# A change to a kernel

A Trainium2 kernel in Tile. Each change is traced through the code before it is run; then its result is given, and at the end why.

## The inputs

From the reference program:

~~~python
D_MODEL = 1024
BATCH = 1
SEQ = 512
DEPTH = 1
N_HEADS = 16
HEAD_DIM = 64
N_KV = 4
HPG = N_HEADS // N_KV
ATTN_DIM = N_HEADS * HEAD_DIM
KV_DIM = N_KV * HEAD_DIM
CMP_BLOCK = 32
CMP_STRIDE = 16
CMP_HIDDEN = 256
SEL_BLOCK = 64
N_SEL = 16
WINDOW = 512
Q_BLOCK = 128
FORCE_BONUS = 1e4
LRU_WIDTH = 1024
LRU_BLOCKS = 16
LRU_BW = LRU_WIDTH // LRU_BLOCKS
CONV_W = 4
LRU_C = 8.0
D_FF = -(-8 * D_MODEL // 768) * 256
IN_DIM = ATTN_DIM + 6 * KV_DIM + 3 * N_HEADS + 2 * LRU_WIDTH + 2 * D_MODEL
EPS = 1e-6
kernel_name = "hybrid_nsa_rglru_gated_block"
~~~

The reference program's inputs, by name, type and shape:

~~~text
x: float32 [1, 512, 1024]
norm1_g: float32 [1, 1024]
w_in: float32 [1, 1024, 6704]
q_norm_g: float32 [1, 64]
k_norm_g: float32 [1, 3, 64]
cmp_pos_k: float32 [1, 32, 64]
cmp_w1_k: float32 [1, 32, 64, 256]
cmp_b1_k: float32 [1, 256]
cmp_w2_k: float32 [1, 256, 64]
cmp_b2_k: float32 [1, 64]
cmp_pos_v: float32 [1, 32, 64]
cmp_w1_v: float32 [1, 32, 64, 256]
cmp_b1_v: float32 [1, 256]
cmp_w2_v: float32 [1, 256, 64]
cmp_b2_v: float32 [1, 64]
conv_w: float32 [1, 4, 1, 1024]
conv_b: float32 [1, 1024]
lru_wa: float32 [1, 16, 64, 64]
lru_ba: float32 [1, 1024]
lru_wi: float32 [1, 16, 64, 64]
lru_bi: float32 [1, 1024]
lru_lambda: float32 [1, 1024]
w_o_attn: float32 [1, 1024, 1024]
w_o_lru: float32 [1, 1024, 1024]
w_out: float32 [1, 1024, 1024]
norm2_g: float32 [1, 1024]
w_gate: float32 [1, 1024, 2816]
w_up: float32 [1, 1024, 2816]
w_down: float32 [1, 2816, 1024]
~~~

## The kernel

This version passes the check below. Parts that the changes do not touch are left out, as marked.

~~~python
import math
from contextlib import ExitStack
import concourse.bass as bass
import concourse.tile as tile
from concourse import mybir
from concourse._compat import with_exitstack
from concourse.masks import make_identity
F32 = mybir.dt.float32
F32R = mybir.dt.float32r
I32 = mybir.dt.int32
AF = mybir.ActivationFunctionType
OP = mybir.AluOpType
# ... lines 13 to 15 left out
P = 128
T = 512
D = 1024
NT = T // P
KT = D // P
NH = 16
NKV = 4
HD = 64
FF = 2816
FT = FF // P
NCMP = 31
# ... lines 27 to 30 left out
C_LRUX = 2608
C_LRUG = 3632
C_MERGE = 4656
V_N1, V_N2, V_CW, V_CB, V_BA, V_BI, V_LAM, V_QG, V_KG, V_PK, V_PV = (
    0, 8, 16, 48, 56, 64, 72, 80, 81, 84, 100)
NVEC = 116
def cm(name, c0):
    return ("cols", name, ((c0, c0 + P),), 0, KT)
def cols(name, ranges, k0, nk):
    return ("cols", name, ranges, k0, nk)
K_COLS = ((1536, 1792), (2048, 2304))
# ... lines 42 to 49 stand in the diff
    L += [("diag", "lru_wa"), ("diag", "lru_wi"), cm("w_in", C_LRUX + P)]
    for c in range(2, 8):
        L += [cm("w_in", C_LRUG + P * c), cm("w_in", C_LRUX + P * c)]
    L += [("w2",)]
    L += [cm("w_in", 1024 + P * c) for c in range(4)]
    for c in range(N_EARLY):
        L += [cm("w_in", C_MERGE + P * c)]
        L += [("w1", "cmp_w1_" + "kv"[j // 4], j % 4) for j in w1_after(c)]
    L += [cols("w_in", K_COLS, 2 * c, 2) for c in range(4)]
    for h in range(2):
        L += [cols("w_in", ((512 * h, 512 * h + 512),), 2 * c, 2) for c in range(4)]
    L += [cols("w_in", V_COLS, 4 * c, 4) for c in range(2)]
    L += [cols("w_in", VG_COLS, 3 * c, min(3, 8 - 3 * c)) for c in range(3)]
    L += [cm("w_in", C_MERGE + P * c) for c in range(N_EARLY, 16)]
    L += [cm("w_o_lru", P * c) for c in range(8)]
    L += [cm("w_o_attn", P * c) for c in range(8)]
    L += [cols("w_out", ((0, D),), k, 1) for k in range(KT)]
# ... lines 67 to 73 stand in the diff
        return key[4] * sum(b - a for a, b in key[2])
    return 256 if key[0] == "w2" else 1024
@with_exitstack
def hybrid_block_kernel(ctx: ExitStack, tc: tile.TileContext, x: bass.AP, wpk: bass.AP,
                        vecs: bass.AP, rows: bass.AP, out: bass.AP):
    nc = tc.nc
    act, dve, pool, pe = nc.scalar, nc.vector, nc.gpsimd, nc.tensor
    ctx.enter_context(tc.manual_schedule())
    def open_pool(**kw):
        es = ExitStack()
        return es.enter_context(tc.tile_pool(reuse_waits="tile", **kw)), es
    def f(ap):
        return ap.bitcast(F32)
    const, _ = open_pool(name="const", bufs=1)
    ctx.enter_context(_)
    dram = ctx.enter_context(tc.tile_pool(name="spill", bufs=1, space=DRAM))
    hpool, _ = open_pool(name="hpool", bufs=16)
    ctx.enter_context(_)
    keys = weight_chunks()
    offs, o = [], 0
    for key in keys:
        offs.append(o)
        o += P * chunk_cols(key)
    class Weights:
# ... lines 98 to 103 stand in the diff
        def load(self, upto):
            while self.loaded <= min(upto, self.last):
                i = self.loaded
                n = chunk_cols(keys[i])
                pool_ = self.raws[i % len(self.raws)]
                raw = pool_.tile([P, 1024], F32, tag="raw", name="raw", bufs=self.raws.count(pool_))
                nc.sync.dma_start(raw[:, :n], bass.AP(tensor=wpk.tensor, offset=wpk.offset + offs[i],
                                                      ap=[[n, P], [1, n]]))
                self.raw[i] = raw[:, :n]
                self.loaded += 1
        def cut_steps(self, upto, on_hi=None, on_lo=None, n_steps=1):
            while self.cut_ <= min(upto, self.stop - 1, self.last):
# ... lines 116 to 122 stand in the diff
                    hi = pool_.tile([P, 1024], F32R, tag="hi", name="whi")[:, :n]
                    lo = pool_.tile([P, 1024], F32R, tag="lo", name="wlo")[:, :n]
                raw = self.raw.pop(i)
                self.parts[i] = (hi, lo)
                self.cut_ += 1
                for c in range(n_steps):
                    sl = slice(c * n // n_steps, (c + 1) * n // n_steps)
                    (on_hi or act.copy)(hi[:, sl], raw[:, sl])
                    yield
                    eng = on_lo or self.los[i % len(self.los)]
                    eng.tensor_tensor(out=lo[:, sl], in0=raw[:, sl], in1=f(hi[:, sl]), op=OP.subtract)
                    yield
        def cut(self, upto, **kw):
            for _ in self.cut_steps(upto, **kw):
                pass
        def get(self, key, k, ahead=1):
            i = self.used
            assert keys[i] == key, (keys[i], key)
            self.used += 1
            self.cut(i + ahead)
            self.load(i + ahead + self.depth)
            hi, lo = self.parts.pop(i)
            return [w.rearrange("p (k c) -> p k c", k=k) for w in (hi, lo)]
    W = Weights()
    def split(hi, lo, src):
        act.copy(hi, src)
        dve.tensor_tensor(out=lo, in0=src, in1=f(hi), op=OP.subtract)
    def split_scaled(hi, lo, src, g):
        act.activation(hi, src, AF.Copy, scale=g)
        dve.scalar_tensor_tensor(lo, src, g, f(hi), op0=OP.mult, op1=OP.subtract)
    def mm3(acc, a, b, start, stop):
        ah, al = a
        bh, bl = b
        pe.matmul(acc, lhsT=ah, rhs=bh, start=start, stop=False)
        pe.matmul(acc, lhsT=ah, rhs=bl, start=False, stop=False)
        pe.matmul(acc, lhsT=al, rhs=bh, start=False, stop=stop)
    def rsqrt_col(y, ss, scale, pool_, v0=None, w0=-0.5 * EPS):
        w = pool_.tile([P, 1], F32, tag="rcw", name="rcw")
        a = pool_.tile([P, 1], F32, tag="rca", name="rca")
        act.activation(a, ss, AF.Sqrt, bias=eps if v0 is None else v0, scale=scale)
# ... lines 163 to 166 left out
    def rsqrt(y, ss, scale, n, pool_):
        v = pool_.tile([P, n], F32, tag="rsv", name="rsv")
        a = pool_.tile([P, n], F32, tag="rsa", name="rsa")
        act.activation(a, ss, AF.Sqrt, bias=eps, scale=scale)
# ... lines 171 to 175 left out
    def square_sum(src, dump, pool_):
        ss = pool_.tile([P, 1], F32, tag="nss", name="nss")
        act.activation(dump, src, AF.Square, accum_out=ss)
        return ss
    ps, ps_es = open_pool(name="ps", bufs=1, space=PSUM)
    PS = {"dense": 4, "s": 2, "t": 2}
    def bank(tag):
        return ps.tile([P, 512], F32, tag=tag, name="ps_" + tag, bufs=PS[tag])
    lru, lru_es = open_pool(name="lru", bufs=1)
    stage2, _ = open_pool(name="stage2", bufs=2, side="right")
    ctx.enter_context(_)
    stage, stage_es = open_pool(name="stage", bufs=3, side="right")
    five = (stage2, stage, stage, stage2, stage)
    W.stage(five, (stage2, stage2, lru), (dve,), 3)
    xa, xa_es = open_pool(name="xa", bufs=2, side="right")
    xs = [xa.tile([P, D], F32, tag="x", name="xt", bufs=4) for _ in range(NT)]
    vec = const.tile([P, NVEC], F32, name="vec")
# ... lines 193 to 197 left out
    nc.sync.dma_start(vec, vecs)
    W.load(0)
    load_x(2)
    W.load(1)
# ... lines 202 to 215 left out
    xn = lru.tile([P, NT, D], F32, tag="m", name="xn")
# ... lines 217 to 220 left out
    def norm1_t(h, k):
        sl = slice(2 * h * P, 2 * h * P + 2 * P)
        pt = bank("t" if k % 2 else "s")[:, :2 * P]
# ... lines 224 to 226 left out
    def mm_cm(acc, w, acts, sl=slice(0, T), between=None):
        wh, wl = w
# ... lines 229 to 234 left out
        acc = bank(tag)
# ... lines 236 to 245 left out
    def lru_consts():
        dve.tensor_scalar(qg, vec[:, V_QG:V_QG + 1], HD ** -0.5, None, op0=OP.mult)
        lam = vec[:, V_LAM:V_LAM + 8]
        e, s, s2, pz = [const.tile([P, 8], F32, name=f"lam{i}") for i in range(4)]
        dve.tensor_scalar(e, lam, -1.0, None, op0=OP.mult)
        dve.tensor_tensor(out=e, in0=e, in1=lam, op=OP.min)
        act.activation(e, e, AF.Sigmoid, bias=tail)
# ... lines 253 to 269 left out
    live = {}
# ... lines 271 to 278 left out
        live[c] = xc
# ... lines 280 to 282 left out
        live[c] = (live[c], xch, xcl)
# ... lines 284 to 288 left out
        live[c] = (xc, pr, pi)
# ... lines 290 to 299 left out
        act.activation(r, pr, AF.Sigmoid, bias=vec[:, V_BA + c:V_BA + c + 1])
        act.activation(t_, r, AF.Tanh, scale=c4[:, c:c + 1])
        act.activation(e1, r, AF.Sigmoid, bias=tail, scale=c8[:, c:c + 1])
        act.activation(i, pi, AF.Sigmoid, bias=vec[:, V_BI + c:V_BI + c + 1])
# ... lines 304 to 314 left out
    def lru_scan(c):
        dve.tensor_tensor(out=tv[:, c, :], in0=tv[:, c, :], in1=mv[:, c, :], op=OP.mult)
        dve.tensor_tensor_scan(mv[:, c, :], av[:, c, :], tv[:, c, :], 0.0, op0=OP.mult, op1=OP.add)
    def lru_outs(*cs):
        outs = []
        for c in cs:
            lr, hi = lt(F32R), lt(F32R)
# ... lines 322 to 324 left out
        for c, lr, hi in outs:
            dve.tensor_tensor(out=lr, in0=f(lr), in1=f(hi), op=OP.subtract)
            for i, m in enumerate((hi, lr)):
                pool.dma_start(lru_d[c, i], f(m))
    lo_half, hi_half = slice(0, 2 * P), slice(2 * P, T)
    acc3 = [bank("dense") for _ in range(3)]
    def step(u, sl, *ks):
        wh, wl = first[u]
        for k in ks:
            mm3(acc3[u][:, sl], (wh[:, k, :], wl[:, k, :]), [m[:, sl] for m in hT[k]], k == 0, k == KT - 1)
    norm1_rows(0)
    norm1_rows(1)
    W.cut(0, on_lo=pool)
    for k in range(KT):
        norm1_t(0, k)
    first = [W.get(cm("w_in", C_LRUG), KT, ahead=0)]
    W.cut(1)
    norm1_rows(2)
    first.append(W.get(cm("w_in", C_LRUX), KT, ahead=0))
    norm1_rows(3)
    W.cut(2)
    W.cut(3, on_lo=pool)
    first.append(W.get(cm("w_in", C_LRUG + P), KT, ahead=0))
# ... lines 348 to 356 left out
    W.cut(4)
# ... lines 358 to 360 left out
    wa = W.get(("diag", "lru_wa"), 8, ahead=0)
    wi = W.get(("diag", "lru_wi"), 8, ahead=1)
    act.copy(gg[:, 0, :], acc3[0])
    lru_conv(0, acc3[1])
    accx = proj_cm(cm("w_in", C_LRUX + P), ahead=1)
    lru_parts(0)
    lru_gates(0)
    for _ in consts:
        pass
    act.copy(gg[:, 1, :], acc3[2])
    for c in range(2, 8):
        accg = proj_cm(cm("w_in", C_LRUG + P * c), ahead=1)
        lru_coeffs(c - 2)
        lru_conv(c - 1, accx)
        accx = proj_cm(cm("w_in", C_LRUX + P * c), ahead=1)
        lru_parts(c - 1)
        if c == 7:
            W.cut(W.used + 1)
        lru_gates(c - 1)
        act.copy(gg[:, c, :], accg)
        if c == 5:
            lru_roots(0, 2)
        elif c == 7:
            lru_roots(4)
        for j in {6: (0, 1), 7: (2, 3)}.get(c, ()):
            lru_scan(j)
        if c == 3:
            pool.iota(dm, pattern=[[-1, 512]], base=384, channel_multiplier=1,
                      allow_small_or_imprecise_dtypes=True)
            pool.iota(cd, pattern=[[P, NT], [-16, 32]], base=-31, channel_multiplier=1,
# ... lines 391 to 396 left out
    xa_es.close()
    bc, bc_es = open_pool(name="bc", bufs=2, side="right")
    bc2, bc2_es = open_pool(name="bc2", bufs=2, side="right")
    kvp = bc2.tile([P, 2, NKV, 256], F32, name="kvp", bufs=1)
    rowt = bc.tile([P, 640], F32, name="rowt", bufs=1)
    nc.sync.dma_start(rowt, rows[:, :640])
    def kv_evac(j, acc, copy):
        for gg2 in range(2):
            for par in range(2):
                o_ = kvp[par * 64:par * 64 + 64, j // 2, 2 * (j % 2) + gg2, :]
                i_ = acc[gg2 * 64:gg2 * 64 + 64, :].rearrange("p (u e) -> p u e", e=2)[:, :, par]
                copy(o_, i_)
    w2 = W.get(("w2",), 4, ahead=2)
    acck = [proj_cm(cm("w_in", 1024), ahead=2)]
# ... lines 411 to 414 left out
    acck.append(proj_cm(cm("w_in", 1024 + P), ahead=2))
    lru_gates(7)
    kv_evac(0, acck[0], act.copy)
    lru_scan(4)
    acck.append(proj_cm(cm("w_in", 1024 + 2 * P), ahead=2))
    kv_evac(1, acck[1], act.copy)
    lru_coeffs(7)
    def merge_gate(c, pool_, acc, **kw):
        mt = pool_.tile([P, T], F32, tag="mt", name="mt", **kw) if pool_ else lt()
        act.activation(mt, acc, AF.Tanh, scale=0.5)
        (nc.sync if pool_ else pool).dma_start(mg_d[c], mt)
    shifted = bc2.tile([P, 8, NKV, 32], F32, name="shifted", bufs=1)
    pool.memset(shifted[:, :, :, NCMP:], 0.0)
    blk = {}
    def blocks_add(kv, v):
        pos = vec[:, (V_PK, V_PV)[kv] + 8 * v:(V_PK, V_PV)[kv] + 8 * v + 8]
        dve.tensor_tensor(out=shifted[:, :, :, :NCMP],
                          in0=kvp[:, kv].rearrange("p g (n j) -> p j g n", j=8)[:, :, :, v:v + NCMP],
                          in1=pos[:, :, None, None].to_broadcast([P, 8, NKV, NCMP]), op=OP.add)
    def blocks_split(kv, v):
        blk[kv, v] = hi, lo = [bc2.tile([P, 8, P], F32R, tag="blk" + m, name="blk" + m) for m in "hl"]
        split(hi, lo, shifted.rearrange("p j g n -> p j (g n)"))
    def hidden_gelu(kv, hid):
        hx = hxt[:, 256 * kv:256 * kv + 256]
        hu = bc.tile([P, 256], F32, tag="hu", name="hu", bufs=1)
        dve.tensor_tensor(out=hx, in0=hid, in1=rowt[:, 256 * kv:256 * kv + 256], op=OP.add)
        dve.tensor_tensor(out=hu, in0=hx, in1=hx, op=OP.mult)
        dve.tensor_scalar(hu, hu, 0.044715, 1.0, op0=OP.mult, op1=OP.add)
        dve.tensor_tensor(out=hu, in0=hu, in1=hx, op=OP.mult)
# ... lines 444 to 446 left out
    def hidden_t(hx):
        pt = bank("t")[:, :256]
# ... lines 449 to 451 left out
        hl = bc.tile([P, 256], F32R, tag="hl", name="hl", bufs=1)
        split_scaled(hh, hl, pt, 0.5)
        return hh, hl
    def second_layer(kv, hp):
        pc = bank("t")[:, :HD]
        for j in range(2):
            mm3(pc, [m[:, j * P:(j + 1) * P] for m in hp], [m[:, 2 * kv + j, :] for m in w2], j == 0, j == 1)
        kc = bc.tile([P, HD], F32, tag="kc", name="kc")
        dve.tensor_tensor(out=kc, in0=pc, in1=rowt[:, 512 + HD * kv:512 + HD * (kv + 1)], op=OP.add)
# ... lines 461 to 469 left out
    def cmp_keys_t(kc2):
        pt = bank("t")[:, :P]
        pe.transpose(pt, kc2, ident)
        spots = [m[:, 96:].rearrange("p (g n) -> p g n", n=P)[:, :, :32] for m in kpad]
        split_scaled(*spots, pt.rearrange("p (g n) -> p g n", n=32),
                     vec[:, V_KG:V_KG + 1])
    def cmp_values(kc):
        vc = bc.tile([P, P], F32R, tag="vc", name="vc", bufs=1)
        split(vc[:, :HD], vc[:, HD:], kc)
        return vc
    def cmp_values_place(vc):
        for h in range(NH):
            g_, i_ = divmod(h, 4)
            pool.tensor_copy(vcx[32 * i_:32 * i_ + 32, h, :], f(vc[32 * g_:32 * g_ + 32, :]))
    hid = [None, None]
    blocks_add(0, 0)
    blocks_split(0, 0)
    acck.append(proj_cm(cm("w_in", 1024 + 3 * P), ahead=2))
    lru_scan(5)
    kv_evac(2, acck[2], act.copy)
    acc = None
    for c in range(N_EARLY):
        prev, acc = acc, proj_cm(cm("w_in", C_MERGE + P * c), ahead=2)
        if c == 5:
            lru_outs(6, 7)
        if c:
            merge_gate(c - 1, None, prev)
        if c == 0:
            kv_evac(3, acck[3], act.copy)
            blocks_add(0, 1)
            blocks_split(0, 1)
        if c in (2, 4):
            blocks_split(1, c // 2 - 1)
        for n in w1_after(c):
            kv, cc = divmod(n, 4)
            wh, wl = W.get(("w1", "cmp_w1_" + "kv"[kv], cc), 4, ahead=int(n in (7, w1_after(c)[-1])))
            if cc == 0:
                hid[kv] = bank("s")[:, :256]
            for jj in range(4):
                mm3(hid[kv], [m[:, 4 * (n % 2) + jj, :] for m in blk[kv, cc // 2]],
                    [w[:, jj, :] for w in (wh, wl)], cc == 0 and jj == 0, cc == 3 and jj == 3)
        W.cut(W.used + 1)
        W.load(W.used + 4)
        if c == 3:
            W.stage(five, (stage2, stage2), (dve,))
        if c == 0:
            lru_roots(6)
        if c in (1, 3):
            blocks_add(1, c // 2)
        if c in (1, 2):
            for j in (4 * c - 4, 4 * c - 2):
                act.activation(gg[:, j:j + 2, :], gg[:, j:j + 2, :], AF.Gelu_apprx_tanh)
        if 2 <= c < 5:
            lru_outs(2 * c - 4, 2 * c - 3)
        if c in (1, 2):
            lru_scan(5 + c)
        if c == 5:
            merge_gate(5, None, acc)
            hxt = bc.tile([P, 512], F32, tag="hx", name="hx", bufs=1)
            hxs = [hidden_gelu(kv, hid[kv]) for kv in range(2)]
            lru_es.close()
            vpool, v_es = open_pool(name="vpool", bufs=1)
            kpool, k_es = open_pool(name="kpool", bufs=16)
            vst = vpool.tile([P, 2, NT, NKV, P], F32R, name="vst")
            vcx = vpool.tile([P, NH, P], F32R, name="vcx")
            kpad = [vpool.tile([P, 96 + NKV * P], F32R, name=f"kpad{i}") for i in range(2)]
            gates = vpool.tile([P, NT, 48], F32, name="gates")
            gcmp = vpool.tile([P, NT, NH], F32, name="gcmp")
            for m in (vcx, *kpad):
                pool.memset(f(m), 0.0)
    bc2_es.close()
    qpool, q_es = open_pool(name="qpool", bufs=16)
    bt, bt_es = open_pool(name="bt", bufs=2, side="right")
    def tm_keys(ranges, step):
        return [cols("w_in", ranges, k, min(step, KT - k)) for k in range(0, KT, step)]
    def square_rows(src):
        ss = bt.tile([P, NT, 8], F32, tag="hss", name="hss")
        for t in range(NT):
            sq = bc.tile([P, 512], F32, tag="hx", name="sq", bufs=1)
            act.activation(sq, src[:, t, :], AF.Square)
            dve.tensor_reduce(ss[:, t, :], sq.rearrange("p (h d) -> p h d", d=HD), AX.X, OP.add)
        box["ss"] = ss
    def scale_rows(src):
        y = bt.tile([P, NT * 8], F32, tag="hsy", name="hsy")
        rsqrt(y, box["ss"].rearrange("p t h -> p (t h)"), 1.0 / HD, NT * 8, bt)
        for t in range(NT):
            v = src[:, t, :].rearrange("p (h d) -> p h d", d=HD)
            dve.tensor_tensor(out=v, in0=v, in1=y[:, 8 * t:8 * t + 8, None].to_broadcast([P, 8, HD]),
                              op=OP.mult)
    def pair_transpose(src, c):
        pt = bank("t")
        for t in range(NT):
            pe.transpose(pt[:, t * P:(t + 1) * P], src[:, t, c * P:(c + 1) * P], ident)
        return pt
    kst, qst = {}, {}
    def key_stacks(kn, c):
        br, gp2 = divmod(c, 2)
        gain = vec[:, V_KG + 1 + br:V_KG + 2 + br]
        pt = pair_transpose(kn, c)
        rows_ = [(slice(r0, r0 + HD), slice(HD - r0, P - r0)) for r0 in (0, HD)]
        stacks = [[kpool.tile([P, T], F32R, tag="k", name="k" + m) for m in "hl"] for _ in rows_]
        for (_, kl), (_, other) in zip(stacks, rows_):
            pool.memset(f(kl[other]), 0.0)
        for (kh, _), (r, _) in zip(stacks, rows_):
            act.activation(kh[r], pt[r], AF.Copy, scale=gain[r])
        for (kh, kl), (r, _) in zip(stacks, rows_):
            dve.scalar_tensor_tensor(kl[r], pt[r], gain[r], f(kh[r]), op0=OP.mult, op1=OP.subtract)
        for i, ((kh, kl), (r, other)) in enumerate(zip(stacks, rows_)):
            dve.tensor_copy(kh[other], f(kh[r]))
            kst[br, 2 * gp2 + i] = (kh, kl)
    def query_stacks(qn, c, h0):
        pt = pair_transpose(qn, c)
        todo = []
        for p0 in (0, HD):
            h = h0 + 2 * c + p0 // HD
            r0 = HD * (h // 4 % 2)
            src, r, other = slice(p0, p0 + HD), slice(r0, r0 + HD), slice(HD - r0, P - r0)
            q = qst[h] = qpool.tile([P, T], F32R, tag="q", name="q")
            act.activation(q[r], pt[src], AF.Copy, scale=qg[src])
            todo.append((q, src, r, other))
        for q, src, r, other in todo:
            dve.scalar_tensor_tensor(q[other], pt[src], qg[src], f(q[r]), op0=OP.mult, op1=OP.subtract)
    def value_stacks(br, t, acc):
        src = acc[:, :256].rearrange("p (g d) -> p g d", d=HD)
        split(vst[:, br, t, :, :HD], vst[:, br, t, :, HD:], src)
    cycle = ["dense"] * 4 + ["s"] * 2
    n_acc = 0
    def proj_tm(ranges, step, n, between):
        nonlocal n_acc
        accs = []
        for _ in range(NT):
            accs.append(bank(cycle[n_acc % 6])[:, :n])
            n_acc += 1
        k = 0
        for c, key in enumerate(tm_keys(ranges, step)):
            w = W.get(key, key[4], ahead=2)
            for t, acc in enumerate(accs):
                for kk in range(key[4]):
                    mm3(acc, [m[:, t * P:(t + 1) * P] for m in hT[k + kk]], [m[:, kk, :] for m in w],
                        k + kk == 0, k + kk == KT - 1)
# ... lines 610 to 613 left out
    W.stop = keys.index(cm("w_in", C_MERGE + P * N_EARLY))
    kn, qn0 = [bt.tile([P, NT, 512], F32, tag="big", name="kqn") for _ in range(2)]
    box = {}
    def between_k(c):
        if c == 1:
            box["h"] = hidden_t(hxs[0])
        elif c == 2:
            box["k"] = cmp_keys(second_layer(0, box["h"]))
            box["h"] = hidden_t(hxs[1])
        elif c == 3:
            cmp_keys_t(box["k"])
            box["v"] = cmp_values(second_layer(1, box["h"]))
    def between_q(src, stacks):
# ... lines 627 to 636 left out
        for t, acc in enumerate(accs):
# ... lines 638 to 658 left out
    for t, acc in enumerate(accs):
        value_stacks(0, t, acc)
    accs = proj_tm(VG_COLS, 3, 304, between_vg)
    for t, acc in enumerate(accs):
# ... lines 663 to 673 left out
    at, at_es = open_pool(name="attn", bufs=2, side="right")
# ... lines 675 to 678 left out
    aT, pcx, bias, accs, probs, stat, pvs, pts = {}, {}, {}, {}, {}, {}, {}, {}
    cstate = {}
    def head_bias(h):
        bias[h] = at.tile([P, 512], F32, tag="bias", name="bias")
        pool.tensor_scalar(bias[h], dm, -slopes[h], 1.0, op0=OP.mult, op1=OP.mult)
    def cmp_scores(g):
        acc = bank("s")
# ... lines 686 to 691 left out
        acc = cstate[g]
# ... lines 693 to 697 left out
        pt = bank("t")
# ... lines 699 to 702 left out
        pt = cstate[g].rearrange("p (t i n) -> p t i n", i=4, n=32)
# ... lines 704 to 717 left out
        sc, _ = cstate[g]
# ... lines 719 to 733 left out
        sc, _ = cstate.pop(g)
        pt = bank("t")
# ... lines 736 to 740 left out
        pt = cstate[g]
# ... lines 742 to 745 left out
        pt, pch = cstate.pop(g)
# ... lines 747 to 753 left out
        acc = accs[h, br, t] = bank("s")[:, :n]
        lq = qst[h][:, t * P:(t + 1) * P]
        pe.matmul(acc, lhsT=lq, rhs=kh[:, :n], start=True, stop=False)
        pe.matmul(acc, lhsT=lq, rhs=kl[:, :n], start=False, stop=True)
# ... lines 758 to 765 left out
        act.activation(p, p, AF.Exp, bias=stat[h][:, 0, br, t:t + 1], scale=-1.0,
                       accum_out=stat[h][:, 1, br, t:t + 1])
# ... lines 768 to 776 left out
    def probs_t(h, gi):
        pt = bank("t")
        o_ = 0
# ... lines 780 to 789 left out
        pt, ph = pts[h, gi]
# ... lines 791 to 798 left out
    def values(h, gi):
        ph, pl = pts.pop((h, gi))
        o_ = 0
# ... lines 802 to 833 left out
    def lru_load(k):
        pool_, tag = (kpool, "k") if k < 3 else (hpool, "h")
        parts = [pool_.tile([P, T], F32R, tag=tag, name="l" + m) for m in "hl"]
# ... lines 837 to 842 left out
        acc = bank("dense")
# ... lines 844 to 850 left out
        for _ in box["cuts"]:
            pass
        return acc
    def filler():
        for c in range(N_EARLY, 16):
# ... lines 856 to 859 left out
            later.append(lambda c=c, acc=acc: merge_gate(c, at, acc, bufs=1))
        for c in range(8):
# ... lines 862 to 867 left out
            pool_, tag = (hpool, "h") if c < 6 else (kpool, "k")
            u = pool_.tile([P, T], F32, tag=tag, name="u")
            later.append(lambda u=u, m=box["m"], acc=acc: dve.scalar_tensor_tensor(u, m, 1.0, acc, op0=OP.add, op1=OP.mult))
            ml.append(u)
# ... lines 872 to 888 left out
    order = [(h, br, t) for h in range(NH) for br in range(2) for t in range(NT)]
# ... lines 890 to 895 left out
    scores(*order[0])
    lag = None
    pend = []
    for n in range(8 * NH + 9):
        H, j = divmod(n, 8)
        h = H - 1
        if n + 1 < len(order):
            scores(*order[n + 1])
        if H < NH:
            row_max(*order[n])
        if j in (0, 4) and 4 <= n <= 8 * NH:
            normalize((n - 4) // 8, 1 - j // 4)
        if lag is not None:
# ... lines 909 to 912 left out
        new = T_AT.get(j) if 0 <= h < NH else None
        if new is not None:
# ... lines 915 to 919 left out
        if H < NH:
            exponent(*order[n])
            if j == 3 and H + 1 < NH:
                head_bias(H + 1)
        if new is not None:
# ... lines 925 to 930 left out
        if new is not None:
            pend.append((n + (3 if new == 0 else 2), h, new))
        while pend and pend[0][0] <= n:
            _, h_, g_ = pend.pop(0)
# ... lines 935 to 939 left out
    for _ in fill:
# ... lines 941 to 943 left out
    for c in range(8):
        mt = gate_tile(c, tag="lr")
        acc = proj_cm(cm("w_o_attn", P * c), [aT[k] for k in range(8)], tag="s", ahead=1)
        dve.scalar_tensor_tensor(mt, mt, 1.0, acc, op0=OP.add, op1=OP.mult)
        dve.tensor_tensor(out=mt, in0=mt, in1=ml[c], op=OP.add)
        hi = hpool.tile([P, T], F32R, tag="h", name="mh")
        lo = hpool.tile([P, T], F32R, tag="h", name="ml")
        split_scaled(hi, lo, mt, 0.5)
        mT.append((hi, lo))
    at_es.close()
    q_es.close()
    k_es.close()
    v_es.close()
# ... lines 957 to 964 stand in the diff
    ctx.enter_context(_)
    h2p, h2_es = open_pool(name="h2p", bufs=1)
    sp, sp_es = open_pool(name="sums", bufs=2)
    ps, _ = open_pool(name="ps_ffn", bufs=8, space=PSUM)
    ctx.enter_context(_)
    PS.clear()
    PS.update(b=8)
    ring = (stage2, stage3, stage3, stage2, stage3)
    first_key = keys.index(cm("w_gate", 0))
    W.stage(ring, (stage2, stage2), (dve,))
    W.last = first_key - 1
    x2_d = dram.tile([NT, P, D], F32, name="x2_d")
    def half(name="t"):
        return fp.tile([P, 512], F32, tag="t", name=name)
    halves = (slice(0, 512), slice(512, D))
    gain2 = [half("gain2") for _ in halves]
    for sl, g in zip(halves, gain2):
        nc.sync.dma_start(g, rows[:, 640 + sl.start:640 + sl.stop])
    x2, xn2, sums, acc = {}, {}, {}, {}
    def x2_load(t):
        x2[t] = sp.tile([P, D], F32, tag="S", name="x2")
        nc.sync.dma_start(x2[t], x[t * P:(t + 1) * P, :])
    def norm2_sums(t):
        xn2[t] = [ga.tile([P, 512], F32, tag="g", name="xn2") for _ in halves]
        ss, v0, w0 = [fp.tile([P, 2], F32, tag="n" + m, name="n" + m, bufs=2) for m in "svw"]
        for h, sl in enumerate(halves):
            v = x2[t][:, sl]
# ... lines 992 to 997 left out
    def x2_store(t):
        nc.sync.dma_start(x2_d[t], x2.pop(t))
# ... lines 1000 to 1007 left out
    h2q = [[h2p.tile([P, 4, T], F32R, name=f"h2{m}{b}") for m in "hl"] for b in range(2)]
    h2T = [[m[:, k % 4, :] for m in h2q[k // 4]] for k in range(KT)]
    h2 = {f"T{i}": [h2p.tile([P, 4, 2 * P], F32R, name=f"h2{m}t{i}") for m in "hl"] for i in range(1, 5)}
    h2.update({f"B{i + 1}{j + 1}": [m[:, :, 256 * j:256 * j + 256] for m in h2q[i]] for i in range(2) for j in range(2)})
    bs, ts = {}, {}
    def block(n, t, src):
        sl = slice((t % 2) * P, (t % 2) * P + P)
        split(*[m[:, :, sl] for m in h2[n]], src.rearrange("p (k n) -> p k n", n=P))
    def norm2_t(t):
        pt = [bank("b") for _ in range(2)]
        for b in range(2):
            for kk in range(4):
                pe.transpose(pt[b][:, kk * P:(kk + 1) * P], xn2[t][b][:, kk * P:(kk + 1) * P], ident)
        if t < 2:
            block("B11", t, pt[0])
            block("B21", t, pt[1])
            bs[t] = pt
# ... lines 1025 to 1030 stand in the diff
        ts[t] = [t1, t2]
    def keep_blocks(t):
        for i in range(2):
            d = half("b")
            act.copy(d, bs[t][i])
            bs[t][i] = d
    def late_sums(t):
        for i in range(2):
            d = hpool.tile([P, 512], F32, tag="h", name="t34")
            dve.tensor_tensor(out=d, in0=ts[t][1], in1=bs[t - 2][i], op=OP.add)
            ts[t].append(d)
# ... lines 1042 to 1046 left out
    B_OF = {1: "B11", 2: "B21", 3: "B22", 4: "T4", 5: "T1", 6: "T2", 7: "T3"}
    SUMS = {"S1": ("A21", OP.add, "A22"), "S2": ("A11", OP.subtract, "S1"),
            "S3": ("A21", OP.subtract, "A11"), "S4": ("A12", OP.add, "S2")}
    NO = FT // 2
    seq = [(o, p) for o in range(NO) for p in ((1, 5, 2, 6, 7, 3, 4) if o else (-1, -2, -3, -4))]
    S, parts, raws = {}, {}, {}
    def two(a):
        return a.rearrange("p (n c) -> p n c", n=2)
    def raw_load(j):
        o, i = divmod(j, 2)
        if o < NO:
            raws[o, i] = rp.tile([P, 2, 1024], F32, tag="raw", name="raw2")
            for n in range(2):
                nc.sync.dma_start(raws[o, i][:, n, :],
                                  bass.AP(tensor=wpk.tensor, offset=wpk.offset + offs[first_key + 2 * j + n],
                                          ap=[[1024, P], [1, 1024]]))
    def a_of(o, name):
        if name[0] == "S":
            return two(S[o, name])
        return raws[o, int(name[1]) - 1][:, :, 512 * (int(name[2]) - 1):512 * int(name[2])]
    def adds(s):
        if s < len(seq) and A_OF.get(seq[s][1], "A")[0] == "S":
            o, p = seq[s]
            name = A_OF[p]
            S[o, name] = S[o, "S2"] if p == 3 else sp.tile([P, 1024], F32, tag="S", name="S")
            a, op, b = SUMS[name]
# ... lines 1073 to 1078 stand in the diff
            pool_ = ring[(first_key + s) % 5]
            hi = pool_.tile([P, 1024], F32R, tag="hi", name="whi")
            lo = pool_.tile([P, 1024], F32R, tag="lo", name="wlo")
            parts[s] = (hi, lo)
            if p < 0:
                split(hi, lo, raws[o, (-p - 1) // 2][:, (-p - 1) % 2, :])
            else:
                split(two(hi), two(lo), a_of(o, A_OF[p]))
            if p in (-2, -4, 4):
                raw_load(2 * o + (3 if p == -2 else 4))
    def product(s):
        hi, lo = parts.pop(s)
        p = seq[s][1]
        b = bank("b")
        bh, bl = h2[B_OF[p]]
        for n in range(2):
            for k in range(4):
                sl = slice(512 * n + k * P, 512 * n + k * P + P)
                mm3(b[:, 256 * n:256 * n + 256], (hi[:, sl], lo[:, sl]), (bh[:, k, :], bl[:, k, :]), k == 0, k == 3)
        return b
    graw = {}
    def g_tile(i):
        if i not in graw:
            pool_, tag = (hpool, "h") if i < 16 else (ga, "g")
            graw[i] = dm if i == FT - 1 else pool_.tile([P, T], F32, tag=tag, name="g")
        return graw[i]
    todo = []
    def gated(i, gate, up, sl=slice(0, T)):
        sg = half("sg")[:, sl]
        act.activation(sg, gate, AF.Silu)
        g = g_tile(i)[:, sl]
        todo.append(lambda: dve.tensor_tensor(out=g, in0=sg, in1=up, op=OP.mult))
    def do_later():
        while todo:
            todo.pop(0)()
    lo_half, hi_half = slice(0, 256), slice(256, 512)
    banks, held = {}, {}
    def post(s):
        o, p = seq[s]
        def add(out, q, u):
            dve.tensor_tensor(out=out, in0=two(banks[q]), in1=two(held[u]), op=OP.add)
        def corner(i, j, q, u):
            c = half("c")
            add(two(c), q, u)
            gated(2 * o + i, c[:, :256], c[:, 256:], (lo_half, hi_half)[j])
        if p == 1:
            held[1] = half("u1")
            act.copy(held[1], banks[1])
        elif p == 2:
            corner(0, 0, 2, 1)
        elif p == 6:
            held[2], held[4] = half("u2"), half("u4")
            add(two(held[2]), 6, 1)
            add(two(held[4]), 5, 2)
        elif p == 7:
            held[3] = half("u3")
            add(two(held[3]), 7, 2)
            corner(1, 1, 5, 3)
        elif p == 3:
            corner(0, 1, 3, 4)
        elif p == 4:
            corner(1, 0, 4, 3)
    def step(s):
        banks[seq[s][1]] = product(s)
        adds(s + AHEAD + 1)
        prep(s + AHEAD)
# ... lines 1145 to 1147 left out
    for t in range(NT):
        acc[t] = [bank("b") for _ in range(2)]
    def out_mm(t, k, w):
        for h in range(2):
            mm3(acc[t][h], [m[:, t * P:(t + 1) * P] for m in mT[k]],
# ... lines 1153 to 1156 left out
    for k in range(KT - late):
        w = W.get(cols("w_out", ((0, D),), k, 1), 1, ahead=2)
        if 1 < k:
            raw_load(k - 2)
        for t in range(NT):
            out_mm(t, k, w)
    ws = [W.get(cols("w_out", ((0, D),), k, 1), 1, ahead=late - 1 - i) for i, k in enumerate(range(KT - late, KT))]
    prep(0)
    prep(1)
    for t in range(NT):
        for k in range(late):
# ... lines 1168 to 1173 stand in the diff
        norm2_sums(t)
        if t in (1, 2):
            x2_store(t - 1)
            x2_load(t + 1)
        if t == 1:
            norm2_root(1)
            norm2_scale(1)
        elif t == 2:
# ... lines 1182 to 1192 stand in the diff
    uacc = []
    def unit(n, sl, between=None):
        w = [m.rearrange("p (k c) -> p k c", k=KT) for m in parts[n]]
        for k in range(KT):
            if between and k == KT // 2:
                between()
            mm3(uacc[n][:, sl], (w[0][:, k, :], w[1][:, k, :]), [m[:, sl] for m in h2T[k]], k == 0, k == KT - 1)
    for n in range(4):
        uacc.append(bank("b"))
# ... lines 1202 to 1208 stand in the diff
    adds(5)
    for n in range(4):
        unit(n, hi_half)
        if n == 0:
            prep(5)
            sum_parts(2)
        elif n == 1:
            prep(6)
            sum_parts(3)
            gated(0, uacc[0], uacc[1])
        elif n == 2:
# ... lines 1220 to 1224 left out
    W.used = W.cut_ = W.loaded = first_key + 2 * FT
    W.last = len(keys) - 1
    gT = {}
    def down_parts(i):
        if i < 2:
            hi, lo = [fp.tile([P, T], F32R, tag="t", name="g" + m) for m in "hl"]
        else:
            pool_, tag = (gb, "gb") if i < 16 else (hpool, "h")
            hi, lo = [pool_.tile([P, T], F32R, tag=tag, name="g" + m) for m in "hl"]
        split(hi, lo, graw.pop(i))
        gT[i] = (hi, lo)
    for s in range(4, len(seq)):
        step(s)
        left = len(seq) - 1 - s
        if left == 4:
            W.load(W.used + 1)
        elif left == 2:
            W.cut(W.used)
            do_later()
            down_parts(0)
        elif left == 1:
            W.cut(W.used + 1)
            do_later()
            down_parts(1)
    post(len(seq) - 1)
# ... lines 1250 to 1286 stand in the diff
    w = {k: a[k][0] for k in a if k != "x"}
    parts = []
    for key in weight_chunks():
        if key[0] == "cols":
            _, name, ranges, k0, nk = key
            m = w[name][k0 * P:(k0 + nk) * P]
            m = np.concatenate([m[:, i:j] for i, j in ranges], axis=1)
            parts.append(m.reshape(nk, P, -1).transpose(1, 0, 2))
        elif key[0] == "diag":
            m = np.zeros((P, 8, P), np.float32)
            for b in range(16):
                r = HD * (b % 2)
                m[r:r + HD, b // 2, r:r + HD] = w[key[1]][b]
            parts.append(m)
        elif key[0] == "w1":
            m = w[key[1]].reshape(16, P, 256)[4 * key[2]:4 * key[2] + 4]
            parts.append(m.transpose(1, 0, 2))
        else:
            m = np.stack([w["cmp_w2_" + s].reshape(2, P, HD) for s in "kv"])
            parts.append(m.transpose(2, 0, 1, 3))
    wpk = np.concatenate([np.ascontiguousarray(p).reshape(-1) for p in parts])
# ... lines 1308 to 1321 left out
def kernel(**inputs):
# ... lines 1323 to 1327 left out
    for name, a in _pack(inputs).items():
        arrays[f"in_{name}_dram"] = a
        args.append(nc.dram_tensor(f"in_{name}_dram", a.shape, mybir.dt.from_np(a.dtype),
                                   kind="ExternalInput").ap())
    args.append(nc.dram_tensor("out_0_dram", (T, D), F32, kind="ExternalOutput").ap())
# ... lines 1333 to 1336 left out
~~~

## The check

Each version is built for the chip and then run in the instruction-level simulator with its race detector on. The run must end, and the outputs must be finite and agree with the reference within bounds. A version can fail by a data race, a semaphore race, a deadlock, NaN or inf, wrong values, a read of memory that it has not written, or a refusal by the build. The simulator fills memory that was never written with NaN and refuses most reads of bytes that still belong to an earlier tile. Tile gives a tile its slot at its first write; tiles of one tag take their slots in the order in which the code first writes them, while other ready work may be reordered; a deadlock over slots is found when the kernel is built. The race detector takes semaphore waits and drains, with what follows from them, as order. Queue order serves between TensorE's matmuls and transposes, except in the row-tile case below; on another engine it does not order a compute instruction's write after an earlier compute instruction's read, whatever the distance. It also counts as data races, when nothing orders them, two engines on one PSUM bank and 32-partition quadrant, reads included; two matmuls from different row tiles of one tiling mode into one bank and quadrant; and two Pool instructions in which different Q7 cores both read or both write the same 16 partitions, the cores being counted from each operand's start partition. A wait on an engine's compute instruction covers its earlier compute instructions. Most reads of SBUF or PSUM bytes last written under another tensor's name are refused, padding included.

## Change 1, to the kernel above

~~~diff
--- before.py
+++ after.py
@@ -42,8 +42,12 @@
 V_COLS = ((1792, 2048),)
 VG_COLS = ((2304, 2608),)
 N_EARLY = 6
+STRASSEN = (2, 4, 6, 8)
+GS_BUFS = (2, 1)
 def w1_after(c):
     return [c] if c < 4 else [2 * c - 4, 2 * c - 3]
+def down_cols(h):
+    return ((256 * h, 256 * h + 256), (512 + 256 * h, 768 + 256 * h))
 def weight_chunks():
     L = []
     L += [cm("w_in", C_LRUG), cm("w_in", C_LRUX), cm("w_in", C_LRUG + P)]
@@ -67,7 +71,7 @@
     for f in range(FT):
         L += [cm("w_gate", P * f), cm("w_up", P * f)]
     for h in range(2):
-        L += [cols("w_down", ((512 * h, 512 * h + 512),), 2 * c, 2) for c in range(FT // 2)]
+        L += [cols("w_down", down_cols(h), 2 * c, 2) for c in range(FT // 2)]
     return L
 def chunk_cols(key):
     if key[0] == "cols":
@@ -98,6 +102,7 @@
         def __init__(self):
             self.loaded, self.cut_, self.used, self.stop = 0, 0, 0, len(keys)
             self.last = len(keys) - 1
+            self.shift = 0
             self.raw, self.parts = {}, {}
         def stage(self, pools, raws, los, depth=2):
             self.pools, self.raws, self.los, self.depth = pools, raws, los, depth
@@ -116,7 +121,7 @@
                 i = self.cut_
                 self.load(i)
                 n = chunk_cols(keys[i])
-                pool_ = self.pools[i % len(self.pools)]
+                pool_ = self.pools[(i + self.shift) % len(self.pools)]
                 if keys[i][0] == "w2":
                     hi, lo = [self.pools[1].tile([P, n], F32R, tag=m, name=m, bufs=1) for m in ("w2h", "w2l")]
                 else:
@@ -957,8 +962,7 @@
     ps_es.close()
     stage3, _ = open_pool(name="stage3", bufs=3, side="right")
     ctx.enter_context(_)
-    rp, _ = open_pool(name="rawpairs", bufs=3, side="right")
-    ctx.enter_context(_)
+    rp, rp_es = open_pool(name="rawpairs", bufs=3, side="right")
     ga, _ = open_pool(name="ga", bufs=5)
     ctx.enter_context(_)
     fp, _ = open_pool(name="fp", bufs=8)
@@ -1025,6 +1029,9 @@
             return
         block("B12", t, pt[0])
         block("B22", t, pt[1])
+        bs[t] = pt
+    def first_sums(t):
+        pt = bs.pop(t)
         t1, t2 = [hpool.tile([P, 512], F32, tag="h", name="t12") for _ in range(2)]
         dve.tensor_tensor(out=t1, in0=pt[0], in1=bs[t - 2][0], op=OP.subtract)
         dve.tensor_tensor(out=t2, in0=t1, in1=pt[1], op=OP.subtract)
@@ -1073,6 +1080,14 @@
             dve.tensor_tensor(out=a_of(o, name), in0=a_of(o, a), in1=a_of(o, b), op=op)
             if p == 3:
                 raw_load(2 * o + 3)
+    def prep_hi(s):
+        hi, lo = parts[s] = [ring[(first_key + s) % 5].tile([P, 1024], F32R, tag=m, name="w" + m) for m in ("hi", "lo")]
+        o, p = seq[s]
+        act.copy(hi, raws[o, (-p - 1) // 2][:, (-p - 1) % 2, :])
+    def prep_lo(s):
+        hi, lo = parts[s]
+        o, p = seq[s]
+        dve.tensor_tensor(out=lo, in0=raws[o, (-p - 1) // 2][:, (-p - 1) % 2, :], in1=f(hi), op=OP.subtract)
     def prep(s):
         if s < len(seq):
             o, p = seq[s]
@@ -1168,6 +1183,8 @@
             if t == 3 and k == late - 1:
                 norm2_t(1)
             out_mm(t, KT - late + k, ws[k])
+        if t == 3:
+            prep_hi(2)
         if t == 1:
             norm2_root(0)
             norm2_scale(0)
@@ -1182,11 +1199,10 @@
             norm2_root(2)
             norm2_t(0)
             norm2_scale(2)
-    prep(2)
     norm2_root(3)
     norm2_scale(3)
-    for t in range(2):
-        keep_blocks(t)
+    prep_lo(2)
+    keep_blocks(0)
     for t in (2, 3):
         x2_store(t)
     AHEAD = 3
@@ -1202,7 +1218,11 @@
         unit(n, lo_half, {1: lambda: norm2_t(2), 2: lambda: norm2_t(3)}.get(n))
         if n == 1:
             prep(3)
-    prep(4)
+            keep_blocks(1)
+            first_sums(2)
+        elif n == 2:
+            prep(4)
+            first_sums(3)
     for t in (2, 3):
         late_sums(t)
     sum_parts(1)
@@ -1250,37 +1270,129 @@
     do_later()
     sp_es.close()
     h2_es.close()
+    rp_es.close()
     gb, _ = open_pool(name="gb", bufs=28)
     ctx.enter_context(_)
-    def wkey(name, h, c):
-        return cols(name, ((512 * h, 512 * h + 512),), 2 * c, 2)
+    gs, _ = open_pool(name="gsums", bufs=2)
+    ctx.enter_context(_)
+    gs2, _ = open_pool(name="gsums2", bufs=2, side="right")
+    ctx.enter_context(_)
+    NG = FT // 2
+    base = W.used
+    Q4 = slice(0, 256), slice(256, 512)
+    gS, wT = {}, {}
+    def quarters(a):
+        return a.rearrange("p (q c) -> p q c", q=4)
+    def g_sums(c):
+        s = gs2.tile([P, 1024], F32, tag="s", name="gs", bufs=1)
+        e, o = graw[2 * c], graw[2 * c + 1]
+        (a11, a21), (a12, a22) = [[m[:, q] for q in Q4] for m in (e, o)]
+        s1, s2, s3, s4 = [s[:, 256 * q:256 * q + 256] for q in range(4)]
+        dve.tensor_tensor(out=s1, in0=a21, in1=a22, op=OP.add)
+        dve.tensor_tensor(out=s3, in0=a11, in1=a21, op=OP.subtract)
+        dve.tensor_tensor(out=s2, in0=s1, in1=a11, op=OP.subtract)
+        dve.tensor_tensor(out=s4, in0=a12, in1=s2, op=OP.subtract)
+        pool_ = (gs, gs, gs2, gs2)[STRASSEN.index(c)]
+        hi, lo = [pool_.tile([P, 1024], F32R, tag="g" + m, name="gs" + m, bufs=GS_BUFS[pool_ is gs2]) for m in "hl"]
+        split(hi, lo, s)
+        gS[c] = hi, lo
+    def w_prep(n):
+        if n >= 2 * NG or base + n < W.cut_:
+            return
+        if n % NG not in STRASSEN:
+            W.cut(base + n)
+            return
+        W.load(base + n)
+        raw = W.raw.pop(base + n)
+        b11, b12, b21, b22 = [raw[:, 256 * q:256 * q + 256] for q in range(4)]
+        t = gs2.tile([P, 1024], F32, tag="t", name="wt", bufs=1)
+        t1, t2, t3, t4 = [t[:, 256 * q:256 * q + 256] for q in range(4)]
+        pairs = []
+        for src in (raw, t):
+            pool_ = W.pools[(base + n + W.shift) % 5]
+            hi, lo = [pool_.tile([P, 1024], F32R, tag=m, name="w" + m) for m in ("hi", "lo")]
+            if src is t:
+                dve.tensor_tensor(out=t1, in0=b12, in1=b11, op=OP.subtract)
+                dve.tensor_tensor(out=t3, in0=b22, in1=b12, op=OP.subtract)
+                dve.tensor_tensor(out=t2, in0=b22, in1=t1, op=OP.subtract)
+                dve.tensor_tensor(out=t4, in0=b21, in1=t2, op=OP.subtract)
+            else:
+                W.shift += 1
+            split(hi, lo, src)
+            pairs.append((hi, lo))
+        wT[n] = pairs
+        W.cut_ += 1
+    def seven(n, R, Q, first, last):
+        c = n % NG
+        e, o = gT[2 * c], gT[2 * c + 1]
+        sh, sl = gS[c]
+        (bh, bl), (th, tl) = wT.pop(n)
+        def a(m, off):
+            return lambda i: [v[:, off + i * P:off + i * P + P] for v in m]
+        S = (sh, sl)
+        for p, lhs, w, q in ((1, a(e, 0), (bh, bl), 0), (2, a(o, 0), (bh, bl), 2), (3, a(S, 768), (bh, bl), 3),
+                             (5, a(S, 0), (th, tl), 0), (6, a(S, 256), (th, tl), 1), (7, a(S, 512), (th, tl), 2),
+                             (4, a(o, 256), (th, tl), 3)):
+            rhs = [v[:, 256 * q:256 * q + 256] for v in w]
+            for i in range(2):
+                if p in R:
+                    mm3(R[p][:, Q4[i]], lhs(i), rhs, first and i == 0, last and i == 1)
+                else:
+                    mm3(Q[i + 2 * (p == 4)][:, Q4[p == 3]], lhs(i), rhs, False, False)
+    def add(out, a, b):
+        dve.tensor_tensor(out=out, in0=a, in1=b, op=OP.add)
+    def columns(d, h):
+        return d.rearrange("p (b q) -> p b q", b=2)[:, :, 256 * h:256 * h + 256]
     for h in range(2):
-        tiles = [(t, 0, 512) for t in range(NT)]
-        if h:
-            tiles[-1:] = [(NT - 1, 0, 256), (NT - 1, 256, 512)]
-        acc = [bank("b") for _ in tiles]
-        for c in range(FT // 2):
-            wh, wl = W.get(wkey("w_down", h, c), 2, ahead=2)
-            if h == 0:
-                for i in range(2 * c + 2, min(2 * c + 4, FT)):
-                    down_parts(i)
-            last = c == FT // 2 - 1
-            order = [(kk, i) for i in range(len(tiles)) for kk in range(2)] if last else \
-                    [(kk, i) for kk in range(2) for i in range(len(tiles))]
-            if c == FT // 2 - 3:
+        spare = [bank("b") for _ in range(4)]
+        Q = [bank("b") for _ in range(4)]
+        if h == 0:
+            Q, spare = spare, Q
+        R = dict(zip((1, 5, 6, 7), spare))
+        u = {}
+        for c in range(NG):
+            n = h * NG + c
+            w_prep(n + 1)
+            w_prep(n + 2)
+            W.load(base + n + 4)
+            if h == 0 and c + 1 < NG:
+                if c + 1 in STRASSEN:
+                    g_sums(c + 1)
+                for i in (2 * c + 2, 2 * c + 3):
+                    if i not in gT:
+                        down_parts(i)
+            if c in STRASSEN:
+                seven(n, R, Q, c == STRASSEN[0], c == STRASSEN[-1])
+            else:
+                wh, wl = [m.rearrange("p (k c) -> p k c", k=2) for m in W.parts.pop(base + n)]
+                ends = c == NG - 1
+                order = [(kk, t) for t in range(NT) for kk in range(2)] if ends else \
+                        [(kk, t) for kk in range(2) for t in range(NT)]
+                for kk, t in order:
+                    k = 2 * c + kk
+                    mm3(Q[t], [m[:, t * P:(t + 1) * P] for m in gT[k]], (wh[:, kk, :], wl[:, kk, :]),
+                        k == 0, k == FT - 1)
+            if c == NG - 3:
                 xr = [half("xr") if t < 1 else ga.tile([P, 512], F32, tag="g", name="xr") for t in range(NT)]
                 for t in range(NT):
-                    nc.sync.dma_start(xr[t], x2_d[t, :, 512 * h:512 * h + 512])
-            for kk, i in order:
-                k = 2 * c + kk
-                t, n0, n1 = tiles[i]
-                mm3(acc[i][:, :n1 - n0], [m[:, t * P:(t + 1) * P] for m in gT[k]],
-                    (wh[:, kk, n0:n1], wl[:, kk, n0:n1]), k == 0, k == FT - 1)
-        for (t, n0, n1), a in zip(tiles, acc):
-            o_ = xr[t][:, n0:n1]
-            n = 512 * h
-            dve.tensor_tensor(out=o_, in0=o_, in1=a[:, :n1 - n0], op=OP.add)
-            nc.sync.dma_start(out[t * P:(t + 1) * P, n + n0:n + n1], o_)
+                    nc.sync.dma_start(two(xr[t]), columns(x2_d[t], h))
+            if c == STRASSEN[-1]:
+                u[1], u[2], u[4] = [half("u") for _ in range(3)]
+                act.copy(u[1], R[1])
+                add(u[2], R[6], u[1])
+                add(u[4], R[5], u[2])
+                add(u[2], R[7], u[2])
+            elif c == STRASSEN[-1] + 1:
+                for i in range(2):
+                    add(xr[i][:, Q4[0]], xr[i][:, Q4[0]], u[1][:, Q4[i]])
+                    add(xr[i][:, Q4[1]], xr[i][:, Q4[1]], u[4][:, Q4[i]])
+                    add(xr[2 + i][:, Q4[0]], xr[2 + i][:, Q4[0]], u[2][:, Q4[i]])
+                add(u[2], R[5], u[2])
+                for i in range(2):
+                    add(xr[2 + i][:, Q4[1]], xr[2 + i][:, Q4[1]], u[2][:, Q4[i]])
+        for t in range(NT):
+            add(xr[t], xr[t], Q[t])
+            nc.sync.dma_start(columns(out[t * P:(t + 1) * P, :], h), two(xr[t]))
 def _pack(inputs):
     import numpy as np
     a = {k: np.asarray(v) for k, v in inputs.items()}
~~~

### Trace

1. The diff, hunk by hunk.
 - Constants: `STRASSEN = (2, 4, 6, 8)`, `GS_BUFS = (2, 1)`, `down_cols(h)`.
 - `weight_chunks`: the w_down chunks keep 2 x 512 = 1024 columns, but the columns come from two 256-wide ranges.
 - `Weights`: `shift` is added to the ring index for the `hi`/`lo` tags.
 - `rp` gets its own exit stack.
 - `norm2_t` is cut in two, with `first_sums` new (PSUM tag `b`, hpool tag `h`).
 - `prep_hi`/`prep_lo` are the halves of `prep(2)`.
 - `keep_blocks`, `prep(4)` and `first_sums` move.
 - The down projection is rewritten: pools `gs` and `gs2`, PSUM `Q` and `R`, and `xr`, `u`, `gS`, `wT`.

2. Does the column choice match the reads and stores? For h=0 the ranges are 0:256 and 512:768. `columns` views a 1024-wide row as `b=2` by 512 and takes 256h:256h+256 of each, which gives the same columns. `two(xr[t])` is [P, 2, 256], so the shapes agree. In a raw chunk the quarters are k0/first, k0/second, k1/first, k1/second, which are b11, b12, b21, b22. This closes.

3. Is the algebra right? With S1=a21+a22, S2=S1-a11, S3=a11-a21, S4=a12-S2 and T1=b12-b11, T2=b22-T1, T3=b22-b12, the code's t4 = b21-T2 is the usual T4 negated, so P4 is added.
 - `Q[i]` first half gets P2 and second half gets P3; `Q[i+2]` first half gets P4.
 - u1=P1, u2=P1+P6, u4=u2+P5, then u2=P1+P6+P7; the last add of R[5] gives C22.
 - The four corners are P1+P2, P1+P6+P5+P3, P1+P6+P7-A22·T4(usual), P1+P6+P7+P5. All are right.

4. PSUM bits. `mm3(R[p][:, Q4[i]], ..., first and i == 0, ...)` starts only at c=2, i=0. The Trainium skill's PSUM page says a first matmul clears the bits of the whole bank, and a later one without the flag overwrites where the bit is clear. So i=1 overwrites at c=2 and both halves accumulate at c=4, 6, 8. `Q` starts at k=0 over all 512 columns. Each DVE add takes one PSUM input, the other operand being `xr` or `u` in SBUF. This closes.

5. Banks: `Q` and `R` take 8 of 8. R is read at c=8 and c=9 of h=0. The h=1 tiles need only reads that stand earlier in the code, namely those of R and the closing `add(xr[t], xr[t], Q[t])`. No cycle arises here.

6. `norm2_t` split. `first_sums(2)` runs after `keep_blocks(0)` and `first_sums(3)` after `keep_blocks(1)`, so `bs[t - 2]` is an SBUF copy by then and each subtract has one PSUM input. `late_sums` reads `bs[0]` and `bs[1]`, which are not popped. At n=1 the banks are bs[1] 2, uacc 2, pt 2, making 6; at n=2 uacc 3 plus pt 2. Both fit in 8.

7. `prep_hi(2)` stands after the t=3 matmuls and uses ring index first_key+2, as `prep(2)` did. `prep_lo(2)` fills `lo` before `unit(2, ...)`. For p=-3 `prep` issued no `raw_load`, so nothing is lost. `prep(4)` still comes after `prep(3)` and before `adds(5)`.

8. Ring and `shift`. `base` is first_key+44, and 44 mod 5 = 4, as 74 mod 5 = 4 for the next pair after the 74 preps. Chunks 0 and 1 are already cut, so `w_prep(1)` returns. `w_prep(2)` takes two consecutive pools, with `W.shift += 1` between, and raises `cut_` to base+3. At c=2 the live pairs are 2 (c=2), 1 (c=3), 2 (c=4), five in all, against 2+3 slots. At c=3 they are 1+2+1. At n=21 `w_prep(22)` returns. Raw: the chunks outstanding after `W.load(base + n + 4)` are n+3 and n+4, against 2 slots. This closes.

9. Right-hand pools: `rp_es.close()` comes with `rp` the last right pool that the printed lines open, then `gs2` opens. In KiB per partition, h2p gives back 64, sp 8 and rp 24, 96 in all; gb takes 56, gs 16, gs2 4+4+8 = 16, 88 in all. Growth is negative at this point.

10. The slots of `gs` and `gs2`. The line is `pool_ = (gs, gs, gs2, gs2)[STRASSEN.index(c)]`, then `hi, lo = [pool_.tile(... tag="g" + m, ..., bufs=GS_BUFS[pool_ is gs2])`.
 - c=2: gs, `GS_BUFS[False]` = 2, first slot.
 - c=4: gs, second slot.
 - c=6: gs2, `GS_BUFS[True]` = 1, the only `gh`/`gl` slot.
 - c=8: gs2, 1 again, the same slot.
 How long does the c=6 pair live? `gS[c] = hi, lo` keeps it, and `seven` reads `sh, sl = gS[c]` without a pop. `g_sums` is called only under `if h == 0 and c + 1 < NG:`. So the c=6 pair, written in trip h=0, c=5, is read by TensorE in h=0, c=6 and again in h=1, c=6 (n=17).

11. Follow that to the machine. In trip h=0, c=7, `g_sums(8)` calls `split(hi, lo, s)`, whose `act.copy(hi, src)` is the first write of the c=8 `gh` tile. It needs the slot that the c=6 `gh` holds. That slot is free only after the c=6 tile's last reader, the `(3, a(S, 768), ...)`, `(5, ...)`, `(6, ...)`, `(7, ...)` matmuls of n=17.
 - Those matmuls stand on TensorE's queue behind the n=8 matmuls, which read the c=8 pair.
 - The n=8 matmuls wait for `act.copy` of the c=8 pair.
 - The copy waits for n=17.
 The cycle is closed.

12. Could anything break it? The two tags are separate (`gh`, `gl`), each with one slot, so neither gives the other room. No line rewrites `gS[6]` for h=1. `tc.manual_schedule()` keeps TensorE's matmuls in the order written, and n=17 accumulates into h=1's banks, so it cannot go ahead of n=8. Release covers all accessors of a tile, so the late reader counts. The cycle holds on every schedule.

13. The other single-slot tiles in gs2: `s` is rewritten each g_sums after its own `split` has read it, and `t` likewise within `w_prep`. Their readers all stand earlier in the code than the next write. These do not block.

14. Weighing: the arithmetic, the PSUM flags, the ring and the moved norm work all close. The one fault is the count of 1 in `GS_BUFS` for the pool that must hold the c=6 and c=8 pairs at once into h=1. It is certain and independent of timing, and a slot deadlock is found when the kernel is built. A less likely form would be a late read of replaced bytes at n=17, if slots were handed over without the later reader. The forecast is a deadlock over the `gh`/`gl` slots of `gs2`.

Verdict before the run: it deadlocks (chance of passing: 3 in 100).

### Result

The version deadlocked.

~~~text
DeadlockException: Deadlock detected!
Tile gsh_9701 (needed by I-9703, InstTensorCopy from kernel.py::153) is waiting for a slot of tag 'gh' of pool 'gsums2' (bufs=1); all of that tag's slots are held by gsh_9589.
Tile raw_9741 (needed by I-9742, InstDMACopy from kernel.py::115) is waiting for a slot of tag 'raw' (without tag= or offset=, a tile's tag is its name) of pool 'stage2' (bufs=2); all of that tag's slots are held by raw_9638, raw_9694.
If the tiles on a line above must be live at the same time, raise bufs= for their tag or give some of them another tag.
  line 1445, in kernel: with _tile.TileContext(nc) as tc:
~~~

## Trying a fix

Steps 10 and 11 found it: `gsh_9701` is the c=8 pair's `gh`, `gsh_9589` the c=6 one, and `bufs=1` is `GS_BUFS[True]`. `raw_9741` follows: its slots likely wait on cuts queued behind I-9703. Repair: a second `gh`/`gl` slot in `gsums2`.

~~~diff
--- before.py
+++ after.py
@@ -44,5 +44,5 @@
 N_EARLY = 6
 STRASSEN = (2, 4, 6, 8)
-GS_BUFS = (2, 1)
+GS_BUFS = (2, 2)
 def w1_after(c):
     return [c] if c < 4 else [2 * c - 4, 2 * c - 3]
~~~

The c=6 and c=8 pairs then each hold a slot through h=1, as the c=2 and c=4 pairs do in `gs`. The price is 8 KiB per partition: `gs2` grows from 16 to 24, just what `rp` gave back on the right, while `gb` and `gs` take the 72 that `h2p` and `sp` freed. The fit has no slack against the printed pools, and a fault later in h=1 could still be hidden; both look unlikely. Chance of passing: 91 in 100.

The patched version passed the check.

The run confirms that a second slot for `gh` and `gl` in `gs2` ends the deadlock, and with it the `raw` wait. It does not test the space total to the KiB, and the patched version was not run on a chip. The patch cures the fault and gives up 8 KiB per partition but no part of the change; `GS_BUFS[pool_ is gs2]` now gives 2 either way.

## Why change 1 failed

Tile's tag rule decides it: a tag with `bufs=1` has one slot, free only after its holder's last accessor, here a matmul of n = 11 + 6 = 17. Before the change the down projection kept no sums: each half read `gT`, whose `gb` tag had 28 slots for the 28 tiles of i = 2 to 15. The build stops while ordering instructions, so no program exists.

The trace in hindsight. Steps 10 and 11 decided it, and the passing run bears them out. Step 12 rests on the written order of matmuls, which `tc.manual_schedule()` keeps.

Step 4 is false in "Each DVE add takes one PSUM input": at c=9 the eight adds of `u` into `xr` in each half take none. The conclusion, at most one, stands.

The other numbers recount: 74 and 44 both leave 4 modulo 5, five live weight pairs at c=2, 96 KiB given back against 88 taken, six banks at n=1. In the patched version 96 are taken.

The trace foresaw the `gh` line but not the `raw` line. The first result settled the slot question and said nothing on the arithmetic; the patched version ran it and passed. The trace named no second fault, and none showed.

To carry over. When a change keeps tiles for a later read, as in a dictionary filled in one pass of a loop and read again in a later one, count for each pool and tag how many stay live until that read and compare with `bufs`. If work that needs another tile of the tag must come before that reader, on the reader's in-order queue or through a chain of waits, the slots must cover both tiles.
